# A change to a kernel

A Trainium2 kernel in Tile for eight cores. Each change is traced through the code before it is run; then its result is given, and at the end why.

## The inputs

From the reference program:

~~~python
D_MODEL = 1024
BATCH = 1
SEQ = 2048
DEPTH = 1
SSM_WIDTH = 512
SSM_GROUP = 16
SSM_GROUPS = SSM_WIDTH // SSM_GROUP
SSM_STATE = 64
ATT_HEADS = 8
ATT_HEAD_DIM = 64
ATT_WIDTH = ATT_HEADS * ATT_HEAD_DIM
KV_LATENT = 128
IDX_HEADS = 4
IDX_HEAD_DIM = 64
TOPK_MAX = 256
Q_BLOCK = 128
FFN_HIDDEN = ((-(-8 * D_MODEL // 3) + 255) // 256) * 256
IN_SIZES = (SSM_WIDTH, ATT_WIDTH, KV_LATENT, IDX_HEADS * IDX_HEAD_DIM, IDX_HEAD_DIM, IDX_HEADS, D_MODEL, D_MODEL)
D_IN = sum(IN_SIZES)
EPS = 1e-6
kernel_name = "hybrid_s5_dsa_swiglu_adaln"
~~~

The reference program's inputs, by name, type and shape, before any split over the cores:

~~~text
x: bfloat16 [1, 2048, 1024]
c: bfloat16 [1, 1024]
w_mod: bfloat16 [1, 1024, 6144]
b_mod: bfloat16 [1, 6144]
norm1_g: bfloat16 [1, 1024]
w_in: bfloat16 [1, 1024, 3524]
ssm_a_re: bfloat16 [1, 32, 64]
ssm_a_im: bfloat16 [1, 32, 64]
ssm_log_dt: bfloat16 [1, 32]
ssm_b_re: bfloat16 [1, 32, 64, 16]
ssm_b_im: bfloat16 [1, 32, 64, 16]
ssm_c_re: bfloat16 [1, 32, 16, 64]
ssm_c_im: bfloat16 [1, 32, 16, 64]
ssm_d: bfloat16 [1, 512]
w_ssm_glu: bfloat16 [1, 512, 2048]
b_ssm_glu: bfloat16 [1, 2048]
kv_norm_g: bfloat16 [1, 128]
idx_k_norm_g: bfloat16 [1, 64]
w_uk: bfloat16 [1, 128, 8, 64]
w_uv: bfloat16 [1, 128, 8, 64]
w_attn_proj: bfloat16 [1, 512, 1024]
w_out: bfloat16 [1, 1024, 1024]
norm2_g: bfloat16 [1, 1024]
w_ffn_gate: bfloat16 [1, 1024, 2816]
w_ffn_up: bfloat16 [1, 1024, 2816]
w_ffn_down: bfloat16 [1, 2816, 1024]
final_g: bfloat16 [1024]
~~~

## The kernel

This version passes the check below. Parts that the changes do not touch are left out, as marked.

~~~python
import math
import numpy as np
import concourse.bass as bass
from concourse import mybir
from concourse.replica_groups import PhysicalAddress, get_dma_mask_from_physical, logical_to_physical_core_id
F32 = mybir.dt.float32
BF16 = mybir.dt.bfloat16
F16 = mybir.dt.float16
ACT = mybir.ActivationFunctionType
OP = mybir.AluOpType
AX = mybir.AxisListType
CORES = ("core_a", "core_b", "hbm")
GROUPS = [list(range(8))]
EPS = 1e-6
NEG = -1.0e30
MAGIC = 12582912.0
TWO_PI = 2.0 * math.pi
D, HID, TOPK = 1024, 2816, 256
C_XS, C_Q, C_IX, C_GA = 0, 512, 1024, 1476
N_IX = 452
SPAN = 2.0 ** 13
ACC = 2.0 ** -14
DELTA = SPAN * 2.0 ** -31
QS = 256.0
NEG_S = -3.0 * SPAN
RLB = 5
NIT = 16
NST = 8
NITA = 15
RING = 6
NPRE = 4
NO_A = (2, 3, 9, 13)
def input_shard_spec():
    return {
        "w_mod": (None, None, CORES),
        "b_mod": (None, CORES),
    }
def kernel(tc, ins, outs):
    nc = tc.nc
    out = outs[0]
    vec, act, pool, pe, sp = nc.vector, nc.scalar, nc.gpsimd, nc.tensor, nc.sync
    import contextlib
    st = contextlib.ExitStack()
    with st:
        cst = st.enter_context(tc.sbuf_pool(name="cst", bufs=1))
        sml = st.enter_context(tc.sbuf_pool(name="sml", bufs=2))
        wk = st.enter_context(tc.sbuf_pool(name="wk", bufs=2))
        big = st.enter_context(tc.sbuf_pool(name="big", bufs=1))
        ring = st.enter_context(tc.sbuf_pool(name="ring", bufs=1))
        phase = contextlib.ExitStack()
        st.enter_context(phase)
        def newpool(name):
            phase.close()
            return phase.enter_context(tc.sbuf_pool(name=name, bufs=1, reuse_waits="tile"))
        er = newpool("er")
        ps = st.enter_context(tc.psum_pool(name="ps", bufs=4))
        pl = st.enter_context(tc.psum_pool(name="pl", bufs=2))
        def T(shape, dt, name, p=cst, **kw):
            return p.tile(list(shape), dt, name=name, **kw)
        def mmps(name="mm"):
            return ps.tile([128, 512], F32, name=name, tag="mm")
        def allgather(dst, src, stream=None):
            with tc.collective(replica_groups=GROUPS, shared_outs=[dst], sems=1, stream=stream) as cc:
                (r,) = cc.sems
                n = len(src.shape) - 1
                f = " ".join("abcd"[:n])
                inc = cc.remote_dma_broadcast_einops(dst, src, remote_sem=r, repeat=f"R p {f} -> S p R {f}")
                cc.wait_inc(r, inc, acquire=[dst])
        def alltoall(dst, src, stream=None):
            with tc.collective(replica_groups=GROUPS, shared_outs=[dst], sems=1, stream=stream) as cc:
                (r,) = cc.sems
                inc = cc.remote_dma_broadcast_einops(
                    dst, src, remote_sem=r, rearrange="R (S c) f -> S (R c) f", sizes={"S": 8, "R": 8})
                cc.wait_inc(r, inc, acquire=[dst])
        ET = mybir.EngineType
        start = contextlib.ExitStack()
        start.enter_context(tc.manual_schedule(engines={ET.PE, ET.Activation, ET.DVE, ET.Pool, ET.SP}))
        crw = T([8, 128], BF16, "crw")
        sp.dma_start(crw[:], ins["c"][0].rearrange("(k p) -> k p", p=128))
        pid = sp.partition_id()
        lvals = nc.inline_tensor(np.repeat(np.arange(8, dtype=np.float32)[:, None], 128, 1).reshape(8, 128, 1))
        lval = T([128, 1], F32, "lval")
        sp.dma_start(lval[:], lvals[bass.ds(pid, 1)].rearrange("o p f -> (o p) f"))
        wmod = T([128, 8, 768], BF16, "wmod", er, tag="w0")
        wmv = ins["w_mod"][0].rearrange("(k p) n -> p k n", p=128)
        sp.dma_start(wmod[:, 0:4], wmv[:, 0:4])
        act.dma_start(wmod[:, 4:8], wmv[:, 4:8])
        x_sb = T([128, 2, D], BF16, "x_sb", big)
        xv = ins["x"][0].rearrange("(t j l) d -> l j t d", l=8, j=128)
        sp.dma_start(x_sb[:], xv[bass.ds(pid, 1)].rearrange("o j t d -> (o j) t d"))
        def wview(name, c0=None, c1=None):
            v = ins[name][0]
            if c0 is not None:
                v = v[:, c0:c1]
            return v.rearrange("(k p) n -> p k n", p=128)
        wix = T([128, 8, N_IX], BF16, "wix", er)
# ... lines 97 to 100 left out
        mhalf = T([128, 8], F32, "mhalf")
# ... lines 102 to 111 left out
        def bcast(ap_1d, n, name):
            t = T([128, n], BF16, name)
            pool.dma_start(t[:], ap_1d.unsqueeze(0).broadcast_to([128, n]))
            return t
        gc = bcast(ins["kv_norm_g"][0], 128, "gc")
        gk = bcast(ins["idx_k_norm_g"][0], 64, "gk")
        def pt_(name, shape=(128, 4), p=cst):
            return T(list(shape), F32, name, p)
        def ptt(o, a, b, op):
            pool.tensor_tensor(out=o, in0=a, in1=b, op=op)
        def pts(o, a, s1, s2, o1, o2=None):
            if o2 is None:
                pool.tensor_scalar(o, a, s1, None, op0=o1)
            else:
                pool.tensor_scalar(o, a, s1, s2, op0=o1, op1=o2)
        pool.memset(wix[:, 0, 0:1], 0.0)
        sp.dma_start(wix[:], wview("w_in", C_IX, C_IX + N_IX))
        def mine(name, pat):
            v = ins[name][0].rearrange("(g s) " + pat + " -> s g " + pat, s=8)
            return v[bass.ds(pid, 1)].rearrange("o g " + pat + " -> (o g) " + pat)
# ... lines 132 to 150 left out
        idb = T([128, 128], BF16, "idb")
# ... lines 152 to 158 left out
        def rsqrt_pool(dst, src, w):
            pool.tensor_tensor(out=dst, in0=src, in1=mhalf[:, 0:w], op=OP.pow)
        tp = ps.tile([128, 512], BF16, name="tp", tag="mm")
# ... lines 162 to 180 left out
        for kh in range(2):
            pm = pl.tile([128, 1024], F32, name="pm", tag="pb")
# ... lines 183 to 187 left out
        tp2 = ps.tile([128, 512], BF16, name="tp2", tag="mm")
# ... lines 189 to 192 left out
        pvec = T([128, 46], F32, "pvec")
# ... lines 194 to 226 left out
        act.activation(dtv[:], ldt[:], ACT.Exp)
        def wtile(name, shape, view, after=None, eng=vec):
            t = T(shape, BF16, name, ring, tag="w", bufs=RING)
            if after is not None:
                eng.tensor_copy(t[:, 0, 0:1], after)
            sp.dma_start(t[:], view)
            return t
# ... lines 234 to 238 left out
        m24 = T([128, 24], BF16, "m24")
# ... lines 240 to 247 left out
        pts_ = [pl.tile([128, 1024], F32, name="pix", tag="pb") for _ in range(2)]
        trs = {}
        def xtrans(t):
            for k in range(8):
                if t == 0 and k % 2 == 0:
                    tx = mmps("tx")
                    trs[k], trs[k + 1] = tx[:, 0:256], tx[:, 256:512]
                pe.transpose(trs[k][:, 128 * t:128 * t + 128], xn[:, t, 128 * k:128 * k + 128], idf[:])
        def proj(k):
            for t in range(2):
                for i, u in enumerate((uh, ul)):
                    pe.matmul(pts_[t][:, 0:N_IX], lhsT=u[:, k, 128 * t:128 * t + 128], rhs=wix[:, k, :],
                              start=(k == 0 and i == 0), stop=(k == 7 and i == 1))
# ... lines 261 to 266 left out
        NP = 9
# ... lines 268 to 277 left out
        are, aim = svec[:, 0:4], svec[:, 4:8]
# ... lines 279 to 292 left out
        def outer(o, v, w):
            ptt(o, v.unsqueeze(1).broadcast_to([128, 4, NP]), w.unsqueeze(2).broadcast_to([128, 4, NP]), OP.mult)
# ... lines 295 to 334 left out
        def xs_proj(gp, g2):
            if g2 == 0:
                pxs.append(mmps("px"))
            g = 2 * gp + g2
            for k in range(8):
                pe.matmul(pxs[gp][:, 256 * g2:256 * g2 + 256], lhsT=wxs[:, k, 128 * g:128 * g + 128], rhs=uh[:, k, :], start=(k == 0), stop=(k == 7))
        def xs_copy(gp):
            act.copy(xst[:, 2 * gp:2 * gp + 2, :].rearrange("p a b -> p (a b)"), pxs[gp][:])
# ... lines 343 to 355 left out
        def q_squares(t):
            for h in range(4):
                act.activation(jq[:, 0:64], pts_[t][:, 128 + 64 * h:192 + 64 * h], ACT.Square, accum_out=s8[:, t, h:h + 1])
        q_squares(0)
        def inv_norm(t):
            vec.tensor_scalar(s8[:, t], s8[:, t], 1e-30, None, op0=OP.add)
            rsqrt_pool(r8[:, t], s8[:, t], 4)
        kth = ps.tile([128, 1024], F16, name="kth", tag="mm")
# ... lines 364 to 377 left out
        KT = T([128, 8, 256], F16, "KT", big, tag="KT")
# ... lines 379 to 386 left out
        def q_ops(t):
# ... lines 388 to 392 left out
            def tr(src, dst):
                th = ps.tile([128, 512], F16, name="thq", tag="mm")
                for h in range(4):
                    pe.transpose(th[:, 128 * h:128 * h + 128], src[:, h].rearrange("p a b -> p (a b)"), idh[:])
                return lambda: act.copy(dst[:, :, 128 * t:128 * t + 128], th[:].rearrange("p (h q) -> p h q", h=4))
# ... lines 398 to 403 left out
        wrow = T([128, 2, 4], F32, "wrow")
        wa = T([128, 2, 4], F32, "wa", sml)
        wsum = T([128, 2], F32, "wsum", sml)
        wn = T([128, 2, 4], F32, "wn", sml)
        lo = T([128, 2], F32, "lo", sml)
        qa[0]()
        qa[1]()
# ... lines 411 to 421 left out
        for t in range(2):
            act.activation(cnf[:, t], pts_[t][:, 0:128], ACT.Copy, scale=rc_[:, t:t + 1])
        pool.tensor_tensor(out=kvs[:, 256:512].rearrange("p (t c) -> p t c", t=2), in0=cnf[:], in1=gc[:].unsqueeze(1).broadcast_to([128, 2, 128]), op=OP.mult)
        vec.tensor_reduce(out=wsum[:], in_=wa[:], axis=AX.X, op=OP.add, apply_absolute_value=True)
        vec.tensor_scalar(wsum[:], wsum[:], gkm[:, 0:1], 8.5, op0=OP.mult, op1=OP.mult)
        vec.tensor_scalar(wsum[:], wsum[:], 1e-30, None, op0=OP.add)
        vec.reciprocal(wsum[:], wsum[:])
        for t in range(2):
            vec.tensor_scalar(wrow[:, t, :], wa[:, t, :], wsum[:, t:t + 1], SPAN * ACC / QS, op0=OP.mult, op1=OP.mult)
        wgv, wuv_ = wview("w_ffn_gate"), wview("w_ffn_up")
        wdv = ins["w_ffn_down"][0].rearrange("(k p) n -> p k n", p=128)
        ptab = nc.inline_tensor(np.repeat((2.0 ** -np.arange(NIT + 1, dtype=np.float32))[None], 128, 0))
        pw2 = T([128, NIT + 1], F32, "pw2")
        sp.dma_start(pw2[:], ptab[:, :])
        idx9 = T([128, 9], F32, "idx9")
        pool.iota(idx9[:], pattern=[[2, 9]], base=0, channel_multiplier=0, allow_small_or_imprecise_dtypes=True)
# ... lines 438 to 440 left out
        md = newpool("md")
        tiles = ((accA, 128, 1024), (accB, 256, 2048))
        steps = [0]
        def score(t, h, r0, on_pool=False):
            acc, n, tot = tiles[t]
            rs_ = 512 // n
            steps[0] += 1
            pi = mmps("pi")[:] if steps[0] % 2 else pl.tile([128, 1024], F32, name="pi", tag="pb")[:, 0:512]
            kr = KT[:, r0:r0 + rs_, 0:n]
            pe.matmul(pi, lhsT=qhT[:, h, 128 * t:128 * t + 128], rhs=kr, start=True, stop=False)
            pe.matmul(pi, lhsT=qlT[:, h, 128 * t:128 * t + 128], rhs=kr, start=False, stop=True)
            av = acc[:, r0:r0 + rs_, :].rearrange("p r j -> p (r j)")
            if on_pool:
                rl = T([128, 4, 256], F32, "rlp", md, tag=("lnr", "Ep")[h % 2])[:, 0:2].rearrange("p a b -> p (a b)")
                act.activation(rl, pi, ACT.Relu)
                pool.tensor_scalar(rl, rl, wrow[:, t, h:h + 1], None, op0=OP.mult)
                pool.tensor_tensor(out=av, in0=av, in1=rl, op=OP.add)
            else:
                rl = T([128, 512], F32, "rl", md, tag="rl", bufs=RLB)
                act.activation(rl[:], pi, ACT.Relu)
                vec.scalar_tensor_tensor(out=av, in0=rl[:], scalar=wrow[:, t, h:h + 1], in1=av, op0=OP.mult, op1=OP.add)
        todo = [(0, h, r0) for h in range(4) for r0 in (0, 4)] + [(1, h, 4) for h in range(4)]
        todo += [(1, h, r0) for h in range(4) for r0 in (0, 2)]
        def score_n(n):
            for _ in range(n):
                score(*todo.pop(0))
        crt = pt_("crt", (128, 2, 4, 16), p=md)
        crn = pt_("crn", (128, 2, 4, 16), p=md)
        def ctab(i):
            tcp = ps.tile([128, 512], BF16, name="tcp", tag="mm")
            pe.transpose(tcp[:, 0:64], crow[:, i].rearrange("p a b -> p (a b)"), idb[0:64, 0:64])
            act.copy(crt[:, i].rearrange("p g c -> p (g c)"), tcp[:, 0:64])
            act.mul(crn[:, i].rearrange("p g c -> p (g c)"), tcp[:, 0:64], -1.0)
        score_n(3)
        cth = ps.tile([128, 1024], F16, name="cth", tag="mm")
        for t in range(2):
            pe.transpose(cth[:, 128 * t:128 * t + 128], kvs[:, 256 + 128 * t:384 + 128 * t], idh[:])
        act.copy(kvs[:, 0:256], cth[:, 0:256])
        kv = T([128, 8, 512], F16, "kv", big)
        allgather(kv[:], kvs[:])
        cT = kv[:, :, 0:256]
        cN = kv[:, :, 256:512].rearrange("p r (t c) -> p r t c", t=2)
        wg = [wtile(f"wg{i}", [128, 8, 512], wview("w_in", C_GA + 512 * i, C_GA + 512 * (i + 1)), kvs[:, 0:1]) for i in range(4)]
        lng = T([128, 2, 4, 256], F32, "lng", md)
        nio = pt_("nio", (128, 256), p=md)
# ... lines 486 to 488 left out
        for hf in range(2):
            ptt(trg[:, 2 * hf:2 * hf + 2], trg[:, 2 * hf:2 * hf + 2], mg[:, hf].unsqueeze(1).broadcast_to([128, 2, 4, NP]), OP.mult)
        ptt(lb[:], lb[:], mg[:, 1, :, 1].unsqueeze(1).broadcast_to([128, 2, 4]), OP.mult)
        m8 = pt_("m8", p=md)
        pool.tensor_copy(m8[:], mg[:, 1, :, 8])
# ... lines 494 to 505 left out
        score_n(1)
        qb_copies = [qb[3](), qb[4]()]
        score_n(1)
        qb_copies[0]()
        score_n(2)
        qb_copies[1]()
        score_n(1)
        for h in range(4):
            todo.insert(2 * h + 1, (1, h, 6))
        score_n(4)
        xs_copy(1)
        score_n(4)
        ctab(0)
        score_n(3)
        ctab(1)
        score_n(5)
        accs = [a[:].rearrange("p r j -> p (r j)") for a in (accA, accB)]
        cst_t = lng
        jkA = T([128, 1024], BF16, "jkA", md, tag="rl", bufs=RLB)
        def tiny(name, w=1):
            return T([128, w], F32, name, sml, tag=name, bufs=2)
        def countA(neg_thr, c, jk=jkA):
            act.activation(jk[:], accs[0], ACT.Sign, scale=1.0 / ACC, bias=neg_thr, accum_out=c)
        cs2 = T([128, 2, 2], F32, "cs2", sml)
        for e in range(2):
            countA(nedge[:, e:e + 1], cs2[:, e, 0:1])
        act.activation(lng[:, 0], lng[:, 1], ACT.Identity, bias=actc[:, 0:1])
        lnrs = {}
        for hf in (0, 1):
            lnrs[hf] = T([128, 4, 256], F32, f"lnr{hf}", md, tag=("lnr", "Ep")[hf])
            act.activation(lnrs[hf][:], lng[:, hf], ACT.Identity, bias=actc[:, 1:2])
            act.activation(lnrs[hf][:], lnrs[hf][:], ACT.Identity, bias=actc[:, 2:3])
        lm1 = pt_("lm1", p=md)
        pts(lm1[:], lb[:, 0], -1.0, None, OP.add)
# ... lines 540 to 549 left out
        def bc16(a):
            return a.unsqueeze(2).broadcast_to([128, 4, 16])
        bbr = pt_("bbr", (128, 4, 16), p=md)
        bbi = pt_("bbi", (128, 4, 16), p=md)
# ... lines 554 to 560 left out
        WET = T([128, 4, 8, 16], BF16, "WET", md)
        WSWT = T([128, 4, 8, 16], BF16, "WSWT", md)
        WY = T([128, 4, 9, 16], BF16, "WY", md)
        WY2 = T([128, 4, 9, 16], BF16, "WY2", md)
        def pair(dst, n, terms, op):
            os_ = []
            for q, (kd, coef) in enumerate(terms):
                o = T([128, 4, 9, 16], F32, f"pr{q}", md, tag=f"pr{q}")
                ptt(o[:, :, 0:n, :], coef.unsqueeze(2).broadcast_to([128, 4, n, 16]),
                    trg[:, kd, :, 0:n].unsqueeze(3).broadcast_to([128, 4, n, 16]), OP.mult)
                os_.append(o[:, :, 0:n, :])
            ptt(dst[:], os_[0], os_[1], op)
        pair(WET, 8, ((0, bbr[:]), (1, bbi[:])), OP.subtract)
        X = T([128, 4, 256], BF16, "X", big, tag="X")
        alltoall(X[:].rearrange("p g j -> p (g j)"), xst[:].rearrange("p g j -> p (g j)"))
        pair(WSWT, 8, ((1, bbr[:]), (0, bbi[:])), OP.add)
        for hf in (0, 1):
            ptt(lng[:, hf], lng[:, hf], lnrs[hf][:], OP.subtract)
        pair(WY, 9, ((2, crt[:, 0]), (3, crt[:, 1])), OP.subtract)
        def f_cst():
            act.activation(cst_t[:], lng[:], ACT.Sin, scale=TWO_PI)
        CTt, STt = cst_t[:, 0], cst_t[:, 1]
        wide = T([128, 2048], F32, "wide", md)
        w16 = wide[:].bitcast(F16)
        y16, j16 = w16[:, 0:2048], w16[:, 2048:4096]
        def countB(thr, c):
            vec.tensor_scalar(j16, y16, thr, None, op0=OP.is_ge, op1=OP.add, accum_out=c)
        wukT = T([128, 4, 128], BF16, "wukT", md)
        qT = T([128, 4, 256], F16, "qT", md, tag="zc")
        qlat = T([128, 8, 256], F16, "qlat", big)
        qlv = qlat[:].rearrange("p (a b) j -> p a b j", b=2)
        def f_wuk():
            tw = ps.tile([128, 512], BF16, name="tw", tag="mm")
            for hp in range(4):
                pe.transpose(tw[:, 128 * hp:128 * hp + 128], wuk[:, 128 * hp:128 * hp + 128], idb[:])
            act.copy(wukT[:].rearrange("p a b -> p (a b)"), tw[:])
        pqs = {}
        def f_q(gp):
            pq = mmps("pq")
            for g2 in range(2):
                hp = 2 * gp + g2
                for k in range(8):
                    pe.matmul(pq[:, 256 * g2:256 * g2 + 256], lhsT=wq[:, k, 128 * hp:128 * hp + 128], rhs=uh[:, k, :],
                              start=(k == 0), stop=(k == 7))
            pqs[gp] = pq
        def f_qc(gp):
            act.copy(qT[:, 2 * gp:2 * gp + 2, :].rearrange("p a b -> p (a b)"), pqs[gp][:])
        def f_ql(h2, hh):
            pa = mmps("pqa")
            for i in range(2):
                hp = 2 * hh + i
                pe.matmul(pa[:, 256 * i:256 * i + 256], lhsT=wukT[64 * h2:64 * h2 + 64, hp, :],
                          rhs=qT[64 * h2:64 * h2 + 64, hp, :], start=True, stop=True)
            act.mul(qlv[:, 2 * hh:2 * hh + 2, h2, :], pa[:].rearrange("p (a j) -> p a j", a=2), 0.125)
        sga = T([128, 8, 256], BF16, "sga", big, tag="qhl")
        sgb = T([128, 8, 256], BF16, "sgb", big)
        pgs = {}
        def f_gmm(i):
            pgs[i] = pg = pl.tile([128, 1024], F32, name="pg", tag="pb")
            for f in range(4):
                for k in range(8):
                    pe.matmul(pg[:, 256 * f:256 * f + 256], lhsT=wg[i][:, k, 128 * f:128 * f + 128], rhs=uh[:, k, :],
                              start=(k == 0), stop=(k == 7))
        def f_gev(i):
            dst = (sga, sgb)[i // 2]
            act.activation(dst[:, 4 * (i % 2):4 * (i % 2) + 4, :].rearrange("p a b -> p (a b)"), pgs[i][:], ACT.Sigmoid)
        gbc = T([128, 3, D], BF16, "gbc", big)
        mrow = T([24, 128], BF16, "mrow")
        def f_row():
            tpm = ps.tile([128, 512], BF16, name="tpm", tag="mm")
            pe.transpose(tpm[0:24, 0:128], m24[:], idb[:])
            act.copy(mrow[:], tpm[0:24, 0:128])
            scr = nc.dram_tensor("gate_rows", [3, D], BF16).ap()
            sp.dma_start(scr.rearrange("i (k p) -> (i k) p", p=128), mrow[:])
            sp.dma_start(gbc[:], scr.unsqueeze(0).broadcast_to([128, 3, D]))
        wes, wps = {}, {}
        def f_we(src, nm):
            dst = T([128, 4, 128], BF16, nm, md, tag="wsw" if nm == "WSW" else nm)
            wes[nm] = dst
            tt_ = ps.tile([128, 512], BF16, name="tt_", tag="mm")
            for g in range(4):
                pe.transpose(tt_[:, 128 * g:128 * g + 128], src[:, g].rearrange("p l c -> p (l c)"), idb[:])
            wps[nm] = tt_
        def f_wec(nm):
            act.copy(wes[nm][:].rearrange("p g m -> p (g m)"), wps[nm][:])
        ss = {}
        WT = T([128, 4, 128], BF16, "WT", md)
        def f_toep():
            fpad = T([128, 4, 240], BF16, "fpad", md)
            ypad = T([128, 4, 256], BF16, "ypad", md)
            ss["pads"] = (fpad, ypad)
            pair(WY2, 9, ((3, crn[:, 0]), (2, crn[:, 1])), OP.add)
            pool.memset(fpad[:], 0.0)
            pool.memset(ypad[:], 0.0)
            ss["dgd"] = dgd = T([128, 4, 128], BF16, "dgd", md, tag="dgd")
            for g in range(4):
                pts(dgd[:, g, :], idf[:], svec[:, 8 + g:9 + g], None, OP.mult)
            pool.tensor_copy(fpad[:, :, 112:128], WET[:, :, 7, :])
            pool.tensor_copy(ypad[:, :, 128:256], WY[:, :, 0:8, :].rearrange("p g l c -> p g (l c)"))
        def f_ptz():
            (fpad, ypad), dgd = ss["pads"], ss["dgd"]
            ptz = pl.tile([128, 1024], F32, name="ptz", tag="pb")
            for g in range(4):
                for l in range(8):
                    pe.matmul(ptz[:, 128 * g:128 * g + 128], lhsT=fpad[:, g, 112 - 16 * l:240 - 16 * l],
                              rhs=ypad[:, g, 128 - 16 * l:256 - 16 * l], start=(l == 0), stop=False)
                pe.matmul(ptz[:, 128 * g:128 * g + 128], lhsT=idb[:], rhs=dgd[:, g, :], start=False, stop=True)
            act.copy(WT[:].rearrange("p g m -> p (g m)"), ptz[:, 0:512])
        def f_ep(gp):
            if gp == 0:
                ss["Ep"] = T([128, 4, 256], F32, "Ep", md, tag="Ep")
                ss["Zs"] = T([128, 4, 256], F32, "Zs", md, tag="lnr")
                pool.memset(ss["Zs"][:, :, 0:1], 0.0)
            pe1, pe2 = mmps("pe1"), mmps("pe2")
            for g2 in range(2):
                g = 2 * gp + g2
# ... lines 677 to 679 left out
            t1 = T([128, 512], F32, "t1", md, tag="rl", bufs=RLB)
            ev = ss["Ep"][:, sl].rearrange("p a b -> p (a b)")
            vec.tensor_tensor(out=ev, in0=pe1[:], in1=CTt[:, sl].rearrange("p a b -> p (a b)"), op=OP.mult)
            vec.tensor_tensor(out=t1[:], in0=pe2[:], in1=STt[:, sl].rearrange("p a b -> p (a b)"), op=OP.mult)
            ptt(ev, ev, t1[:], OP.add)
        def f_zs(gp):
            Ep, Zs = ss["Ep"], ss["Zs"]
            for g in (2 * gp, 2 * gp + 1):
                vec.tensor_tensor_scan(out=Zs[:, g, 1:256], data0=m8[:, g:g + 1].broadcast_to([128, 255]), data1=Ep[:, g, 0:255],
                                       initial=0.0, op0=OP.mult, op1=OP.add)
            if gp == 0:
                ss["zc"] = T([128, 4, 256], BF16, "zc", md, tag="zc")
                ss["zsn"] = T([128, 4, 256], BF16, "zsn", md, tag="zsn")
                pool.memset(ss["zc"][:, :, 0:1], 0.0)
                pool.memset(ss["zsn"][:, :, 0:1], 0.0)
            sl = slice(2 * gp, 2 * gp + 2)
            ptt(ss["zc"][:, sl, 1:256], Zs[:, sl, 1:256], CTt[:, sl, 0:255], OP.mult)
            ptt(ss["zsn"][:, sl, 1:256], Zs[:, sl, 1:256], STt[:, sl, 0:255], OP.mult)
        gy = T([128, 4, 256], BF16, "gy", big, tag="xst")
        def f_y(gp):
            py = mmps("py")
            for g2 in range(2):
                g = 2 * gp + g2
                o = py[:, 256 * g2:256 * g2 + 256]
                pe.matmul(o, lhsT=WT[:, g, :], rhs=X[:, g, :], start=True, stop=False)
                pe.matmul(o, lhsT=WY[:, g, 1:9, :].rearrange("p l c -> p (l c)"), rhs=ss["zc"][:, g, :], start=False, stop=False)
                pe.matmul(o, lhsT=WY2[:, g, 1:9, :].rearrange("p l c -> p (l c)"), rhs=ss["zsn"][:, g, :], start=False, stop=True)
            act.activation(gy[:, 2 * gp:2 * gp + 2, :].rearrange("p a b -> p (a b)"), py[:], ACT.Gelu_apprx_tanh)
        from functools import partial as P_
        fill = {0: [P_(f_qc, 0)], 1: [P_(f_qc, 1)], 2: [P_(f_wec, "WE"), f_cst], 3: [P_(f_wec, "WSW"), P_(f_gev, 0)],
                4: [P_(f_ql, 0, 0), P_(f_ep, 0), P_(f_ep, 1), f_toep, P_(f_gmm, 2)], 5: [P_(f_gev, 1), P_(f_gmm, 3)], 6: [],
                7: [P_(f_zs, 0)], 8: [P_(f_zs, 1)], 9: [P_(f_gev, 2), P_(f_ql, 0, 1)],
                10: [f_ptz], 11: [P_(f_gev, 3)], 12: [P_(f_ql, 1, 0), P_(f_ql, 1, 1)], 13: [P_(f_y, 0)], 14: [P_(f_y, 1)]}
        f_row()
        f_wuk()
        for gp in range(2):
            f_q(gp)
        f_we(WET, "WE")
        f_gmm(0)
        f_we(WSWT, "WSW")
        f_gmm(1)
        ttA = tiny("ttA")
        vec.tensor_scalar(y16, accs[1], 1.0 / ACC, None, op0=OP.mult)
        for e in range(2):
            countB(edges[e], cs2[:, e, 1:2])
        ge, lt_ = tiny("ge", 4), tiny("lt_", 4)
        lo2, hi2, wd2 = (tiny(nm, 2) for nm in ("lo2", "hi2", "wd2"))
        csf = cs2[:].rearrange("p e t -> p (e t)")
        vec.tensor_tensor(out=lt_[:], in0=csf, in1=cut4[:], op=OP.is_lt)
        vec.tensor_tensor(out=ge[:], in0=csf, in1=cut4[:], op=OP.is_ge)
        for m6_, on, big_ in ((m6lo, lt_, NEG), (m6hi, ge, -NEG)):
# ... lines 731 to 733 left out
        vec.tensor_tensor(out=wd2[:], in0=hi2[:], in1=lo2[:], op=OP.subtract)
        wts = [T([128, NIT + 1], F32, f"wt{t}", sml, bufs=1) for t in range(2)]
        wt1 = wts[1]
        tt1 = tiny("ttB")
        vec.scalar_tensor_tensor(out=tt1[:], in0=wd2[:, 1:2], scalar=0.5, in1=lo2[:, 1:2], op0=OP.mult, op1=OP.add)
        vec.scalar_tensor_tensor(out=ttA[:], in0=wd2[:, 0:1], scalar=-0.5, in1=lo2[:, 0:1], op0=OP.mult, op1=OP.subtract)
# ... lines 740 to 743 left out
        itA = [0]
        def stepA_count(jk=jkA):
            state[0][2] = tiny("cA")
            countA(state[0][0][:, 0:1], state[0][2][:], jk)
        def stepA():
            stepA_count()
            sg = tiny("sgA")
            act.activation(sg[:], state[0][2][:], ACT.Sign, scale=-1.0, bias=cutA[:, 0:1])
            itA[0] += 1
            nt = tiny("ntA")
            act.activation(nt[:], sg[:], ACT.Identity, scale=state[0][1][:, itA[0]:itA[0] + 1], bias=state[0][0][:, 0:1])
            state[0][0] = nt
        def stepA_less():
            wt = state[0][1]
            dl = tiny("dlA")
            vec.tensor_scalar(dl[:], state[0][2][:], cuts[0], wt[:, itA[0]:itA[0] + 1], op0=OP.is_lt, op1=OP.mult)
            state[0][2] = dl
            itA[0] += 1
        def stepA_move():
            if itA[0] < NITA:
                nt = tiny("ntA")
                vec.scalar_tensor_tensor(out=nt[:], in0=state[0][2][:], scalar=state[0][1][:, itA[0]:itA[0] + 1], in1=state[0][0][:],
                                         op0=OP.subtract, op1=OP.add)
                state[0][0] = nt
        for i in range(NIT):
            tt, wt = state[1]
            ib = i % NST
            ix = ib if ib == NST - 1 else ib + 1
            c = tiny("cB")
            countB(tt, c[:])
            stepping = i not in NO_A and itA[0] < NITA
            if stepping:
                stepA()
            dl = tiny("dlB")
            vec.tensor_scalar(dl[:], c[:], cuts[1], wt[:, ib:ib + 1], op0=OP.is_ge, op1=OP.mult)
            tn = tiny("ttB")
            vec.scalar_tensor_tensor(out=tn[:], in0=dl[:], scalar=wt[:, ix:ix + 1], in1=tt, op0=OP.subtract, op1=OP.add)
            state[1][0] = tn[:]
            if ib == NST - 1:
# ... lines 783 to 797 left out
                if i + 1 < NIT:
                    wt = T([128, NIT + 1], F32, "wtB", sml, bufs=1)
                    vec.tensor_scalar(wt[:], pw2[:], w2[:, 0:1], 0.5, op0=OP.mult, op1=OP.mult)
                    loB = l2[:]
# ... lines 802 to 805 left out
            for fn in fill.get(i, ()):
                fn()
        mbA = T([128, 1024], BF16, "mbA", big)
        mbB = T([128, 2048], BF16, "mbB", big)
        mbs = (mbA, mbB)
        counts = {}
        def finish(t):
            tot = 1024 * (t + 1)
            if t == 0:
                loA = tiny("loA")
                vec.scalar_tensor_tensor(out=loA[:], in0=state[0][0][:], scalar=-1.0, in1=state[0][2][:], op0=OP.mult, op1=OP.subtract)
                state[0] = [loA, state[0][1][:, NITA - 1:NITA]]
            lo, wd_ = state[t]
            nhi = tiny(f"nhi{t}")
            vec.tensor_scalar(nhi[:], lo[:], -1.0, wd_[:, 0:1], op0=OP.mult, op1=OP.subtract)
            hi = tiny(f"hi{t}")
            vec.tensor_scalar(hi[:], lo[:], wd_[:, 0:1], ACC, op0=OP.add, op1=OP.mult)
            low = tiny(f"low{t}")
            vec.scalar_tensor_tensor(out=low[:], in0=wd_[:, 0:1], scalar=-0.5, in1=lo[:], op0=OP.mult, op1=OP.add)
            c = tiny(f"ch{t}", t + 1)
            def count(i):
                jk = jkA if t == 1 else T([128, 1024], BF16, "jkC", at, tag="hn", bufs=2)
                act.activation(jk[:], accs[t][:, 1024 * i:1024 * i + 1024], ACT.Sign, scale=1.0 / ACC, bias=nhi[:, 0:1], accum_out=c[:, i:i + 1])
            counts[t] = count
            if t == 1:
                y = wide
                vec.scalar_tensor_tensor(out=y[:], in0=accs[t], scalar=hi[:, 0:1], in1=accs[t], op0=OP.is_ge, op1=OP.subtract, reverse1=True)
            else:
                y = T([128, 1024], F32, "yA", big, tag="KT")
                pool.tensor_scalar(y[:], accs[t], hi[:, 0:1], NEG, op0=OP.is_ge, op1=OP.mult)
                pool.tensor_tensor(out=y[:], in0=y[:], in1=accs[t], op=OP.add)
            yield
            if t == 0:
                count(0)
            rk = tiny(f"rk{t}")
            pool.tensor_scalar(rk[:], c[:, 0:1], -1.0, 2.0 * TOPK - 2.5 - tot, op0=OP.mult, op1=OP.add)
            if t == 1:
                pool.tensor_tensor(out=rk[:], in0=rk[:], in1=c[:, 1:2], op=OP.subtract)
            pool.tensor_scalar(rk[:], rk[:], 16.0, None, op0=OP.min)
            oh = tiny(f"oh{t}", 9)
            pool.tensor_scalar(oh[:], idx9[:], rk[:, 0:1], None, op0=OP.subtract)
            pool.tensor_tensor(out=oh[:], in0=oh[:], in1=oh[:], op=OP.mult)
            if t == 0:
                yield
            v9 = tiny(f"v9{t}", 9)
            vec.memset(v9[:, 8:9], NEG)
            vec.max(out=v9[:, 0:8], in_=y[:, 0:tot])
            yield
            thr = tiny(f"thr{t}")
            sel = tiny(f"sel{t}", 9)
            vec.scalar_tensor_tensor(out=sel[:], in0=oh[:], scalar=1.0, in1=v9[:], op0=OP.is_lt, op1=OP.mult, accum_out=thr[:])
            if t == 0:
                yield
            vec.scalar_tensor_tensor(out=thr[:], in0=low[:], scalar=ACC, in1=thr[:], op0=OP.mult, op1=OP.max)
            if t == 0:
                yield
            vec.tensor_scalar(mbs[t][:], accs[t], thr[:, 0:1], NEG, op0=OP.is_lt, op1=OP.mult)
        stepA_count()
        finB = finish(1)
        next(finB)
        counts[1](0)
        counts[1](1)
        warm = tiny("warm")
        act.activation(warm[:], mhalf[:, 0:1], ACT.Exp)
        stepA_less()
        stepA_move()
        wglu = [wtile(f"wglu{i}", [128, 2, 2048], wview("w_ssm_glu")[:, 2 * i:2 * i + 2, :]) for i in range(2)]
        wap = wtile("wap", [128, 4, 1024], wview("w_attn_proj"))
        wo = [wtile(f"wo{i}", [128, 4, 1024], wview("w_out")[:, 4 * i:4 * i + 4, :]) for i in range(2)]
        GY = T([128, 4, 256], BF16, "GY", big, tag="X")
        alltoall(GY[:].rearrange("p g j -> p (g j)"), gy[:].rearrange("p g j -> p (g j)"))
        yss = T([128, 8, 256], BF16, "yss", big)
        hb = T([128, 8], F32, "hb")
        pool.tensor_scalar(hb[:], pvec[:, 38:46], 0.5, None, op0=OP.mult)
        next(finB)
        def glu(f):
            pv = mmps("pv")
            for half in range(2):
                for g in range(4):
                    c0 = 1024 * half + 128 * f
                    pe.matmul(pv[:, 256 * half:256 * half + 256], lhsT=wglu[g // 2][:, g % 2, c0:c0 + 128], rhs=GY[:, g, :],
                              start=(g == 0), stop=(g == 3))
            sg = T([128, 256], F32, "sg", wk, tag="w", bufs=11)
            act.activation(sg[:], pv[:, 256:512], ACT.Tanh, scale=0.5, bias=hb[:, f:f + 1])
            sv = T([128, 256], F32, "sv", wk, tag="w", bufs=11)
            act.activation(sv[:], pv[:, 0:256], ACT.Identity, bias=pvec[:, 30 + f:31 + f])
            svs[f] = (sg, sv)
        svs = {}
        def glu_gate(f):
            sg, sv = svs.pop(f)
            pool.tensor_scalar(sg[:], sg[:], 0.5, 0.5, op0=OP.mult, op1=OP.add)
            pool.tensor_tensor(out=sv[:], in0=sg[:], in1=sv[:], op=OP.mult)
            pool.tensor_tensor(out=yss[:, f, :], in0=sv[:], in1=sga[:, f, :], op=OP.mult)
        def logits_half(n, hf):
            t, h = heads[n]
            w = (128, 256)[t]
            rsl = 512 // w
            pb = pl.tile([128, 1024], F32, name="pb", tag="pb")
            for q2 in range(2):
                r0 = (hf * 2 + q2) * rsl
                pe.matmul(pb[:, 512 * q2:512 * q2 + 512], lhsT=qlat[:, h, 128 * t:128 * t + 128],
                          rhs=cT[:, r0:r0 + rsl, 0:w], start=True, stop=True)
            hs[n].setdefault("pb", []).append(pb)
        heads = [(t, h) for t in (1, 0) for h in range(8)]
        hs = [{} for _ in heads]
        logits_half(0, 0)
        logits_half(0, 1)
        for f in range(4):
            glu(f)
            glu_gate(f)
            if f == 1:
                stepA_count()
        for _ in finB:
            pass
        stepA_less()
        stepA_move()
        for f in range(4, 8):
            glu(f)
        at = newpool("at")
        attT = T([128, 4, 256], BF16, "attT", big)
        pairs, oTs = {}, {}
        def a_mask(n):
            t, h = heads[n]
            o = hs[n]["o"] = 1024 * (n % 2) if t == 0 else 0
            ng = hs[n - 1]["ng"] if o else T([128, 2048], F32, "ng", at, tag="ng", bufs=2)
            m0 = -NEG
            for hf, pb in enumerate(hs[n]["pb"]):
                m1 = T([128, 1], F32, "m1", sml, tag="m1", bufs=6)
                vec.tensor_tensor_reduce(out=ng[:, o + 1024 * hf:o + 1024 * hf + 1024], in0=pb[:], in1=mbs[t][:, 1024 * hf:1024 * hf + 1024],
                                         scale=-1.0, scalar=m0, op0=OP.add, op1=OP.min, accum_out=m1[:])
                m0 = m1[:, 0:1]
            hs[n].update(ng=ng, m=m0)
        def a_exp(n):
            t, h = heads[n]
            tot = 1024 * (t + 1)
            if n % 2 == 0:
                pairs[n // 2] = dict(Z=T([128, 2], F32, "Z", sml, tag="Z", bufs=3), PT=T([128, 16, 2, 128], F16, "PT", at, tag="PT", bufs=2))
            o = hs[n]["o"]
            P = hs[n - 1]["P"] if o else T([128, 2048], F16, "P", at, tag="P", bufs=2)
            act.activation(P[:, o:o + tot], hs[n]["ng"][:, o:o + tot], ACT.Exp, scale=-1.0, bias=hs[n]["m"],
                           accum_out=pairs[n // 2]["Z"][:, n % 2:n % 2 + 1])
            hs[n]["P"] = P
        def a_trans(n):
            t, h = heads[n]
            hs[n]["tr"] = []
            for k8 in range(t + 1):
                tr = ps.tile([128, 8, 128], F16, name="tr", tag="mm")
                o = hs[n]["o"] + 1024 * k8
                for j in range(8):
                    pe.transpose(tr[:, j, :], hs[n]["P"][:, o + 128 * j:o + 128 * j + 128], idh[:])
                hs[n]["tr"].append(tr)
        def a_evict(n, dve=False):
            t, h = heads[n]
            for k8, tr in enumerate(hs[n]["tr"]):
                o = pairs[n // 2]["PT"][:, 8 * k8:8 * k8 + 8, n % 2, :]
                if dve or (k8 if t == 1 else n % 2) == 0:
                    vec.tensor_copy(o, tr[:])
                else:
                    act.copy(o, tr[:])
        def a_sums(p):
            z = pairs[p]
            vec.reciprocal(z["Z"][:], z["Z"][:])
            dgz = T([128, 2, 128], F16, "dgz", sml)
            for i in range(2):
                pool.tensor_scalar(dgz[:, i, :], idh[:], z["Z"][:, i:i + 1], None, op0=OP.mult)
            z["dgz"] = dgz
        def a_bcast(p):
            z = pairs[p]
            z["pz"] = pz = mmps("pz")
            pe.matmul(pz[:, 0:256], lhsT=ones_h[:], rhs=z["dgz"][:].rearrange("p h q -> p (h q)"), start=True, stop=True)
            z["zb"] = T([128, 256], F32, "zb", at, tag="zb", bufs=2)
        def a_zcopy(p):
            z = pairs[p]
            act.copy(z["zb"][:], z["pz"][:, 0:256])
        def a_values(p):
            t = heads[2 * p][0]
            z = pairs[p]
            nkt = 8 * (t + 1)
            z["po"] = po = mmps("po")
            for kt in range(nkt):
                cw = cN[:, kt, 0, :] if t == 0 else cN[:, kt // 2, kt % 2, :]
                pe.matmul(po[:, 0:256], lhsT=cw, rhs=z["PT"][:, kt].rearrange("p h q -> p (h q)"), start=(kt == 0), stop=(kt == nkt - 1))
        def a_scale(p):
            t = heads[2 * p][0]
            z = pairs[p]
            if t not in oTs:
                oTs[t] = T([128, 8, 128], F16, "oT", at, tag="oT", bufs=2)
            zb = z["zb"]
            h0 = heads[2 * p][1]
            vec.tensor_tensor(out=oTs[t][:, h0:h0 + 2, :].rearrange("p h q -> p (h q)"), in0=z["po"][:, 0:256], in1=zb[:], op=OP.mult)
        def a_out(t):
            pu = mmps("pu")
            for h in range(8):
                pe.matmul(pu[64 * (h % 2):64 * (h % 2) + 64, 128 * (h // 2):128 * (h // 2) + 128],
                          lhsT=wuv[:, 64 * h:64 * h + 64], rhs=oTs[t][:, h, :], start=True, stop=True)
            act.copy(attT[:, :, 128 * t:128 * t + 128], pu[:].rearrange("p (a q) -> p a q", a=4))
        mg_ = T([128, 8, 256], BF16, "mrg", at)
        h = T([128, 2, D], F32, "h", big, tag="accB")
        u2s = [T([128, 4, 256], BF16, "u2a", big, tag="KT"), T([128, 4, 256], BF16, "u2b", big, tag="qhl")]
        def u2(k, c0, c1):
            return u2s[k // 4][:, k % 4, c0:c1]
        ms = {}
        def f32tmp():
            return T([128, 1024], F32, "tg", at, tag="tg")
        def m_pp(t):
            ms["pp"] = {f: mmps("pp") for f in ((0, 4, 6) if t == 0 else (0, 4))}
            for f in range(8):
                f0 = max(i for i in ms["pp"] if i <= f)
                for k in range(4):
                    pe.matmul(ms["pp"][f0][:, 128 * (f - f0):128 * (f - f0) + 128], lhsT=wap[:, k, 128 * f:128 * f + 128], rhs=attT[:, k, 128 * t:128 * t + 128],
                              start=(k == 0), stop=(k == 3))
        def m_mix(t):
            tmp = f32tmp()
            ts_ = slice(128 * t, 128 * t + 128)
            tv = tmp[:].rearrange("p (f q) -> p f q", f=8)
            for i, pp in ms["pp"].items():
                n = 4 if i == 0 or t == 1 else 2
                fs = slice(i, i + n)
                vec.tensor_tensor(out=tv[:, fs], in0=pp[:, 0:128 * n].rearrange("p (f q) -> p f q", f=n), in1=sgb[:, fs, ts_], op=OP.mult)
                (pool if i == 0 or t == 1 else vec).tensor_tensor(out=mg_[:, fs, ts_], in0=tv[:, fs], in1=yss[:, fs, ts_], op=OP.add)
        def m_wo(t, c0, c1):
            b0 = 512 * (c0 // 512) if t == 1 else c0
            if c0 == b0:
                ms[t, b0] = pl.tile([128, 1024], F32, name="pw", tag="pb") if t == 1 else mmps("pw")
            for k in range(8):
                pe.matmul(ms[t, b0][:, c0 - b0:c1 - b0], lhsT=mg_[:, k, 128 * t:128 * t + 128],
                          rhs=wo[k // 4][:, k % 4, c0:c1], start=(k == 0), stop=(k == 7))
        def m_res(t, c0, c1):
            if c0 == 0:
                ms["v", t] = T([128, 2], F32, "r2v", sml, tag=f"r2v{t}")
            cs = slice(c0, c1)
            vec.tensor_tensor(out=h[:, t, cs], in0=ms[t, c0][:, 0:c1 - c0], in1=gbc[:, 0, cs], op=OP.mult)
            (pool if t == 1 else vec).tensor_tensor(out=h[:, t, cs], in0=h[:, t, cs], in1=x_sb[:, t, cs], op=OP.add)
        def m_sq(t, q, c0, c1):
            sqh = T([128, 768], BF16, "sqh", at, tag="sqh")
            act.activation(sqh[:, 0:c1 - c0], h[:, t, c0:c1], ACT.Square, scale=D ** -0.5, accum_out=ms["v", t][:, q:q + 1])
        def m_norm(t):
            v = ms["v", t]
            vec.tensor_scalar(v[:, 0:1], v[:, 0:1], v[:, 1:2], EPS, op0=OP.add, op1=OP.add)
            r = T([128, 1], F32, "r2", sml, tag=f"r2r{t}")
            rsqrt_pool(r[:], v[:, 0:1], 1)
            hn = T([128, D], BF16, "hn", at, tag="hn", bufs=2)
            if t == 1:
                act.activation(hn[:], h[:, t, :], ACT.Copy, scale=r[:, 0:1])
            else:
                vec.tensor_scalar(hn[:], h[:, t, :], r[:, 0:1], None, op0=OP.mult)
            ms["hn"] = hn
        def m_u2t(t):
            ms["tu"] = []
            for a in range(2):
                tu = ps.tile([128, 512], BF16, name="tu", tag="mm")
                for k in range(4):
                    pe.transpose(tu[:, 128 * k:128 * k + 128], ms["hn"][:, 512 * a + 128 * k:512 * a + 128 * k + 128], idb[:])
                ms["tu"].append(tu)
        def m_u2e(t):
            for k in range(8):
                o, i_ = u2(k, 128 * t, 128 * t + 128), ms["tu"][k // 4][:, 128 * (k % 4):128 * (k % 4) + 128]
                if (k >= 4) != (t == 1):
                    act.activation(o, i_, ACT.Identity, scale=a2[:, k:k + 1], bias=shift2[:, k:k + 1])
                else:
                    vec.tensor_scalar(o, i_, a2[:, k:k + 1], shift2[:, k:k + 1], op0=OP.mult, op1=OP.add)
        def gup(ch):
            w = T([128, 2, 8, 256], BF16, "wgu", ring, tag="w", bufs=RING)
            sp.dma_start(w[:, 0], wgv[:, :, 256 * ch:256 * ch + 256])
            sp.dma_start(w[:, 1], wuv_[:, :, 256 * ch:256 * ch + 256])
            return w
# ... lines 1072 to 1145 left out
        def ffn1(i):
            pf = mmps("pf")
            for q in range(2):
                for k in range(8):
                    pe.matmul(pf[:, 128 * q:128 * q + 128], lhsT=wgu[i // 2][:, q, k, 128 * (i % 2):128 * (i % 2) + 128],
                              rhs=u2(k, 128, 256), start=(k == 0), stop=(k == 7))
            sl_ = T([128, 256], F32, "sl_", wk, tag="w", bufs=11)
            act.activation(sl_[:, 0:128], pf[:, 0:128], ACT.Silu)
            act.copy(sl_[:, 128:256], pf[:, 128:256])
            pool.tensor_tensor(out=hid1[:, i, :], in0=sl_[:, 0:128], in1=sl_[:, 128:256], op=OP.mult)
# ... lines 1156 to 1232 left out
        def phys(arm, r):
            return logical_to_physical_core_id(arm.logical - arm.logical % 8 + r, arm.node_id_4)
# ... lines 1235 to 1257 left out
~~~

## The check

Each version is built for the chip and then run in the instruction-level simulator with its race detector on. The run must end, and the outputs must be finite and agree with the reference within bounds. A version can fail by a data race, a semaphore race, a deadlock, NaN or inf, wrong values, a read of memory that it has not written, or a refusal by the build. The simulator fills memory that was never written with NaN and refuses most reads of bytes that still belong to an earlier tile. Tile gives a tile its slot at its first write; tiles of one tag take their slots in the order in which the code first writes them, while other ready work may be reordered; a deadlock over slots is found when the kernel is built.

## Change 1, to the kernel above

~~~diff
--- before.py
+++ after.py
@@ -29,7 +29,7 @@
 NITA = 15
 RING = 6
 NPRE = 4
-NO_A = (2, 3, 9, 13)
+NO_A = (2, 3, 11, 12)
 def input_shard_spec():
     return {
         "w_mod": (None, None, CORES),
@@ -466,6 +466,21 @@
                 score(*todo.pop(0))
         crt = pt_("crt", (128, 2, 4, 16), p=md)
         crn = pt_("crn", (128, 2, 4, 16), p=md)
+        wukT = T([128, 4, 128], BF16, "wukT", md)
+        def f_wuk():
+            tw = ps.tile([128, 512], BF16, name="tw", tag="mm")
+            for hp in range(4):
+                pe.transpose(tw[:, 128 * hp:128 * hp + 128], wuk[:, 128 * hp:128 * hp + 128], idb[:])
+            act.copy(wukT[:].rearrange("p a b -> p (a b)"), tw[:])
+        gbc = T([128, 3, D], BF16, "gbc", big)
+        mrow = T([24, 128], BF16, "mrow")
+        def f_row():
+            tpm = ps.tile([128, 512], BF16, name="tpm", tag="mm")
+            pe.transpose(tpm[0:24, 0:128], m24[:], idb[:])
+            act.copy(mrow[:], tpm[0:24, 0:128])
+            scr = nc.dram_tensor("gate_rows", [3, D], BF16).ap()
+            sp.dma_start(scr.rearrange("i (k p) -> (i k) p", p=128), mrow[:])
+            sp.dma_start(gbc[:], scr.unsqueeze(0).broadcast_to([128, 3, D]))
         def ctab(i):
             tcp = ps.tile([128, 512], BF16, name="tcp", tag="mm")
             pe.transpose(tcp[:, 0:64], crow[:, i].rearrange("p a b -> p (a b)"), idb[0:64, 0:64])
@@ -518,6 +533,8 @@
         ctab(0)
         score_n(3)
         ctab(1)
+        f_row()
+        f_wuk()
         score_n(5)
         accs = [a[:].rearrange("p r j -> p (r j)") for a in (accA, accB)]
         cst_t = lng
@@ -577,6 +594,7 @@
         for hf in (0, 1):
             ptt(lng[:, hf], lng[:, hf], lnrs[hf][:], OP.subtract)
         pair(WY, 9, ((2, crt[:, 0]), (3, crt[:, 1])), OP.subtract)
+        pair(WY2, 9, ((3, crn[:, 0]), (2, crn[:, 1])), OP.add)
         def f_cst():
             act.activation(cst_t[:], lng[:], ACT.Sin, scale=TWO_PI)
         CTt, STt = cst_t[:, 0], cst_t[:, 1]
@@ -585,15 +603,9 @@
         y16, j16 = w16[:, 0:2048], w16[:, 2048:4096]
         def countB(thr, c):
             vec.tensor_scalar(j16, y16, thr, None, op0=OP.is_ge, op1=OP.add, accum_out=c)
-        wukT = T([128, 4, 128], BF16, "wukT", md)
         qT = T([128, 4, 256], F16, "qT", md, tag="zc")
         qlat = T([128, 8, 256], F16, "qlat", big)
         qlv = qlat[:].rearrange("p (a b) j -> p a b j", b=2)
-        def f_wuk():
-            tw = ps.tile([128, 512], BF16, name="tw", tag="mm")
-            for hp in range(4):
-                pe.transpose(tw[:, 128 * hp:128 * hp + 128], wuk[:, 128 * hp:128 * hp + 128], idb[:])
-            act.copy(wukT[:].rearrange("p a b -> p (a b)"), tw[:])
         pqs = {}
         def f_q(gp):
             pq = mmps("pq")
@@ -624,15 +636,6 @@
         def f_gev(i):
             dst = (sga, sgb)[i // 2]
             act.activation(dst[:, 4 * (i % 2):4 * (i % 2) + 4, :].rearrange("p a b -> p (a b)"), pgs[i][:], ACT.Sigmoid)
-        gbc = T([128, 3, D], BF16, "gbc", big)
-        mrow = T([24, 128], BF16, "mrow")
-        def f_row():
-            tpm = ps.tile([128, 512], BF16, name="tpm", tag="mm")
-            pe.transpose(tpm[0:24, 0:128], m24[:], idb[:])
-            act.copy(mrow[:], tpm[0:24, 0:128])
-            scr = nc.dram_tensor("gate_rows", [3, D], BF16).ap()
-            sp.dma_start(scr.rearrange("i (k p) -> (i k) p", p=128), mrow[:])
-            sp.dma_start(gbc[:], scr.unsqueeze(0).broadcast_to([128, 3, D]))
         wes, wps = {}, {}
         def f_we(src, nm):
             dst = T([128, 4, 128], BF16, nm, md, tag="wsw" if nm == "WSW" else nm)
@@ -649,7 +652,6 @@
             fpad = T([128, 4, 240], BF16, "fpad", md)
             ypad = T([128, 4, 256], BF16, "ypad", md)
             ss["pads"] = (fpad, ypad)
-            pair(WY2, 9, ((3, crn[:, 0]), (2, crn[:, 1])), OP.add)
             pool.memset(fpad[:], 0.0)
             pool.memset(ypad[:], 0.0)
             ss["dgd"] = dgd = T([128, 4, 128], BF16, "dgd", md, tag="dgd")
@@ -706,12 +708,39 @@
                 pe.matmul(o, lhsT=WY2[:, g, 1:9, :].rearrange("p l c -> p (l c)"), rhs=ss["zsn"][:, g, :], start=False, stop=True)
             act.activation(gy[:, 2 * gp:2 * gp + 2, :].rearrange("p a b -> p (a b)"), py[:], ACT.Gelu_apprx_tanh)
         from functools import partial as P_
+        yss = T([128, 8, 256], BF16, "yss", big)
+        hb = T([128, 8], F32, "hb")
+        wglu = []
+        warm = T([128, 1], F32, "warm", sml)
+        def f_wglu():
+            wglu.extend(wtile(f"wglu{i}", [128, 2, 2048], wview("w_ssm_glu")[:, 2 * i:2 * i + 2, :]) for i in range(2))
+        def f_exch():
+            act.activation(warm[:], mhalf[:, 0:1], ACT.Exp)
+            ss["GY"] = GY = T([128, 4, 256], BF16, "GY", big, tag="X")
+            alltoall(GY[:].rearrange("p g j -> p (g j)"), gy[:].rearrange("p g j -> p (g j)"))
+            pool.tensor_scalar(hb[:], pvec[:, 38:46], 0.5, None, op0=OP.mult)
+        def glu(f):
+            pv = mmps("pv")
+            for half in range(2):
+                for g in range(4):
+                    c0 = 1024 * half + 128 * f
+                    pe.matmul(pv[:, 256 * half:256 * half + 256], lhsT=wglu[g // 2][:, g % 2, c0:c0 + 128], rhs=ss["GY"][:, g, :],
+                              start=(g == 0), stop=(g == 3))
+            sg = T([128, 256], F32, "sg", wk, tag="w", bufs=11)
+            act.activation(sg[:], pv[:, 256:512], ACT.Tanh, scale=0.5, bias=hb[:, f:f + 1])
+            sv = T([128, 256], F32, "sv", wk, tag="w", bufs=11)
+            act.activation(sv[:], pv[:, 0:256], ACT.Identity, bias=pvec[:, 30 + f:31 + f])
+            svs[f] = (sg, sv)
+        svs = {}
+        def glu_gate(f):
+            sg, sv = svs.pop(f)
+            pool.tensor_scalar(sg[:], sg[:], 0.5, 0.5, op0=OP.mult, op1=OP.add)
+            pool.tensor_tensor(out=sv[:], in0=sg[:], in1=sv[:], op=OP.mult)
+            pool.tensor_tensor(out=yss[:, f, :], in0=sv[:], in1=sga[:, f, :], op=OP.mult)
         fill = {0: [P_(f_qc, 0)], 1: [P_(f_qc, 1)], 2: [P_(f_wec, "WE"), f_cst], 3: [P_(f_wec, "WSW"), P_(f_gev, 0)],
-                4: [P_(f_ql, 0, 0), P_(f_ep, 0), P_(f_ep, 1), f_toep, P_(f_gmm, 2)], 5: [P_(f_gev, 1), P_(f_gmm, 3)], 6: [],
-                7: [P_(f_zs, 0)], 8: [P_(f_zs, 1)], 9: [P_(f_gev, 2), P_(f_ql, 0, 1)],
-                10: [f_ptz], 11: [P_(f_gev, 3)], 12: [P_(f_ql, 1, 0), P_(f_ql, 1, 1)], 13: [P_(f_y, 0)], 14: [P_(f_y, 1)]}
-        f_row()
-        f_wuk()
+                4: [P_(f_ql, 0, 0), P_(f_ep, 0), P_(f_ep, 1), P_(f_ql, 0, 1), P_(f_gmm, 2), f_toep], 5: [P_(f_gev, 1), P_(f_ql, 1, 0), P_(f_ql, 1, 1), P_(f_gmm, 3)], 6: [P_(f_zs, 0)],
+                7: [P_(f_zs, 1)], 8: [P_(f_gev, 2), f_ptz], 10: [P_(f_gev, 3), f_wglu], 11: [P_(f_y, 0)],
+                12: [P_(f_y, 1), f_exch], 14: [P_(glu, 0), P_(glu_gate, 0)], 15: [P_(glu, 1), P_(glu_gate, 1)]}
         for gp in range(2):
             f_q(gp)
         f_we(WET, "WE")
@@ -860,42 +889,14 @@
             if t == 0:
                 yield
             vec.tensor_scalar(mbs[t][:], accs[t], thr[:, 0:1], NEG, op0=OP.is_lt, op1=OP.mult)
-        stepA_count()
+        stepA()
         finB = finish(1)
         next(finB)
         counts[1](0)
         counts[1](1)
-        warm = tiny("warm")
-        act.activation(warm[:], mhalf[:, 0:1], ACT.Exp)
-        stepA_less()
-        stepA_move()
-        wglu = [wtile(f"wglu{i}", [128, 2, 2048], wview("w_ssm_glu")[:, 2 * i:2 * i + 2, :]) for i in range(2)]
         wap = wtile("wap", [128, 4, 1024], wview("w_attn_proj"))
         wo = [wtile(f"wo{i}", [128, 4, 1024], wview("w_out")[:, 4 * i:4 * i + 4, :]) for i in range(2)]
-        GY = T([128, 4, 256], BF16, "GY", big, tag="X")
-        alltoall(GY[:].rearrange("p g j -> p (g j)"), gy[:].rearrange("p g j -> p (g j)"))
-        yss = T([128, 8, 256], BF16, "yss", big)
-        hb = T([128, 8], F32, "hb")
-        pool.tensor_scalar(hb[:], pvec[:, 38:46], 0.5, None, op0=OP.mult)
         next(finB)
-        def glu(f):
-            pv = mmps("pv")
-            for half in range(2):
-                for g in range(4):
-                    c0 = 1024 * half + 128 * f
-                    pe.matmul(pv[:, 256 * half:256 * half + 256], lhsT=wglu[g // 2][:, g % 2, c0:c0 + 128], rhs=GY[:, g, :],
-                              start=(g == 0), stop=(g == 3))
-            sg = T([128, 256], F32, "sg", wk, tag="w", bufs=11)
-            act.activation(sg[:], pv[:, 256:512], ACT.Tanh, scale=0.5, bias=hb[:, f:f + 1])
-            sv = T([128, 256], F32, "sv", wk, tag="w", bufs=11)
-            act.activation(sv[:], pv[:, 0:256], ACT.Identity, bias=pvec[:, 30 + f:31 + f])
-            svs[f] = (sg, sv)
-        svs = {}
-        def glu_gate(f):
-            sg, sv = svs.pop(f)
-            pool.tensor_scalar(sg[:], sg[:], 0.5, 0.5, op0=OP.mult, op1=OP.add)
-            pool.tensor_tensor(out=sv[:], in0=sg[:], in1=sv[:], op=OP.mult)
-            pool.tensor_tensor(out=yss[:, f, :], in0=sv[:], in1=sga[:, f, :], op=OP.mult)
         def logits_half(n, hf):
             t, h = heads[n]
             w = (128, 256)[t]
@@ -910,15 +911,13 @@
         hs = [{} for _ in heads]
         logits_half(0, 0)
         logits_half(0, 1)
-        for f in range(4):
+        for f in range(2, 4):
             glu(f)
             glu_gate(f)
-            if f == 1:
-                stepA_count()
+            if f == 2:
+                stepA()
         for _ in finB:
             pass
-        stepA_less()
-        stepA_move()
         for f in range(4, 8):
             glu(f)
         at = newpool("at")
~~~

### Trace

1. The diff, hunk by hunk.
- `NO_A` becomes `(2, 3, 11, 12)`.
- `wukT`, `f_wuk`, `gbc`, `mrow` and `f_row` are defined earlier. `f_row()` and `f_wuk()` run after `ctab(1)` and before `score_n(5)` (PSUM tag "mm", SP queue).
- `pair(WY2, ...)` moves from `f_toep` to just after `pair(WY, ...)` (Pool, tags pr0/pr1).
- `yss`, `hb`, `wglu`, `warm`, `glu` and `glu_gate` are defined before the loop. New `f_wglu` (ring tag "w") and `f_exch` (GY on tag "X", alltoall) are added.
- `fill` is rescheduled.
- After the loop, `stepA_count`/`stepA_less`/`stepA_move` becomes `stepA()`, twice. `glu` now runs 2..3 there, then 4..7.

2. Does the A search keep its number of steps? Sixteen trips less four in `NO_A` give 12 steps before and after, so `itA` leaves the loop at 12. The old tail ran count, less and move twice, reaching 14; the new one calls `stepA()` twice, also 14. `finish(0)` uses column `NITA - 1` = 14 and needs `state[0][2]` to hold a `dl`. The 15th count with `stepA_less` is in neither version's printed lines, so it lies in left-out lines (1072-1145 is the likely place). It would rewrite `state[0][2]` before use.

3. Is the move the same value? The old one has `dl = wt[k]*(c < cut)` and `nt = tt + dl - wt[k+1]`. With halving widths that is `tt + wt[k+1]` when c is below the cut and `tt - wt[k+1]` otherwise. `stepA` computes Sign(cutA - c) times `wt[k+1]` plus `tt`, the same two values. The loop already takes 12 steps this way against the same threshold column. Tags cA, sgA and ntA have two buffers and each step reads only the preceding `nt`, so the rotation holds.

4. Early `f_row` and `f_wuk`. `m24` is made near line 240, and `idb` earlier. `wuk` is defined in a left-out line, so its place cannot be read. It is a 2-D weight slice, and the left-out blocks between the old and new call sites sit in coefficient arithmetic or inside `f_ep`. PSUM: `tpm` and `tw` each take an "mm" slot and are copied out by ACT at once, ahead of the next `score` Relu on ACT. PE never needs a fifth live "mm" tile. Parity in `score` depends on `steps`, which is not touched. On SP, the `gate_rows` store waits for `mrow` and the `gbc` load for the store; neither needs a later instruction.

5. `WY2` early. Its operands are `crn`, written by both `ctab` calls, and `trg`, already read by the pairs before it. The tile `WY2` is created before `pair` is defined. The pr0/pr1 order stays WET, WSWT, WY, WY2, all on Pool, and each reuse follows the earlier `ptt`. Its first reader, `f_y`, is at trip 11.

6. PSUM "mm" in the loop. Entering trip 0 the four slots hold pq0, pq1, WE and WSW, evicted by ACT in trips 0, 1, 2 and 3. In trip 4, pqa(0,0) takes slot 0, pe1 and pe2 of `f_ep(0)` slots 1 and 2, and pe1 of `f_ep(1)` slot 3. The next pe2 takes slot 0 after `act.mul`. Then pqa(0,1) takes slot 1 after DVE's product with CTt. Could ACT hold up that DVE product? CTt comes from `f_cst` at trip 2, earlier on ACT. In trip 5, pqa(1,0) and pqa(1,1) follow slots 2 and 3 likewise. Part of `f_ep` is left out, but its DVE reads are printed. No cycle appears.

7. PSUM "pb", two slots. pg0 and pg1 fill them. `f_gev(0)` at trip 3 frees the first for pg2 in trip 4, and `f_gev(1)` at trip 5 precedes `f_gmm(3)`. At trip 8, `f_gev(2)` stands before `f_ptz`, so ptz gets pg2's slot, then its copy frees it. pg3 goes at trip 10. After the loop `logits_half` takes two free slots.

8. Tag "zc": qT and zc share one buffer. All four `f_ql` pairs, (0,0), (0,1), (1,0) and (1,1), now run by trip 5; the memset of zc comes at trip 6. The last qT read therefore precedes the first zc write in program order. `f_toep` (trip 4) sets `pads` and `dgd` before `f_ptz` (trip 8), which fills WT before `f_y` (trip 11). `f_zs` at 6 and 7 follows `f_ep`.

9. Ring "w". wglu0 and wglu1 are loaded at trip 10, then wap, wo0 and wo1 after the loop: the same first-write order. The six or so earlier holders seen (wg0..3, and wq and wxs if in the ring) are last read by `f_gmm(3)` at trip 5 or before, so SP is not left waiting on a later reader. `wglu` is filled at 10 and first indexed at 14.

10. The exchange. GY takes X's buffer at trip 12, after both `f_y` calls, the last X readers. The release of X depends on all its accessors, and the collective's ready signals guard peers' writes into it. gy is wholly written by the two Gelu evictions before the alltoall reads it. Each core sends only after its own gy, and nothing ahead of the send waits on GY, so no cross-core cycle forms. The printed collectives keep the order kv, X, GY.

11. Early `glu`. At trip 14 PE waits for GY and ACT then waits for PE, which only stalls `stepA` at trip 15. `hb` is written on Pool in `f_exch`, `ss["GY"]` is set there, and `sga` is complete at trip 5. The wk tag "w" has 11 buffers; glu 0..3 pair with their gates, and 4..7 hold eight. `yss` rows 0 to 3 are each written once, two in the loop and two after it. PSUM is read by ACT only, never Pool. Were the active table sets wrong, results would be garbage: the Trainium skill's ScalarE page says the back end places a load before every activation that needs one, so mixing Gelu, Exp, Sign and Tanh costs time only.

12. Weighing. The riskiest new access is GY landing in X's buffer inside the loop. It is closed by `P_(f_y, 1), f_exch`, in that order, with the release tied to X's readers. The remaining doubt lies in left-out lines: the 15th step, where `wuk` is defined, and any later use of the bare name `GY`. The forecast is that the version passes.

Verdict before the run: it passes the check (chance of passing: 85 in 100).

### Result

The version passed the check.

## Why change 1 passed

A near version deadlocked:

~~~text
concourse.bass_interp.DeadlockException: Deadlock detected!
Tile zc_1214 (needed by I-1216, InstMemset from kernel.py::695) is waiting for a slot of tag 'zc' (without tag= or offset=, a tile's tag is its name) of pool 'md' (bufs=1); all of that tag's slots are held by qT_885.
Tile wgu_2048 (needed by I-2049, InstDMACopy from kernel.py::1068) is waiting for a slot of tag 'w' of pool 'ring' (bufs=6); all of that tag's slots are held by wap_1470, wglu0_1333, wglu1_1335, wgu_2008, wo0_1472, wo1_1474.
If the tiles on a line above must be live at the same time, raise bufs= for their tag or give some of them another tag.
[cut]
~~~

From that version to this one:

~~~diff
--- before.py
+++ after.py
@@ -739,7 +739,7 @@
             pool.tensor_tensor(out=yss[:, f, :], in0=sv[:], in1=sga[:, f, :], op=OP.mult)
         fill = {0: [P_(f_qc, 0)], 1: [P_(f_qc, 1)], 2: [P_(f_wec, "WE"), f_cst], 3: [P_(f_wec, "WSW"), P_(f_gev, 0)],
-                4: [P_(f_ql, 0, 0), P_(f_ep, 0), P_(f_ep, 1), P_(f_gmm, 2), f_toep], 5: [P_(f_gev, 1), P_(f_gmm, 3)], 6: [P_(f_zs, 0)],
-                7: [P_(f_zs, 1), P_(f_ql, 0, 1)], 8: [P_(f_gev, 2), f_ptz], 9: [P_(f_ql, 1, 0)], 10: [P_(f_gev, 3), f_wglu], 11: [P_(f_y, 0)],
-                12: [P_(f_y, 1), P_(f_ql, 1, 1), f_exch], 14: [P_(glu, 0), P_(glu_gate, 0)], 15: [P_(glu, 1), P_(glu_gate, 1)]}
+                4: [P_(f_ql, 0, 0), P_(f_ep, 0), P_(f_ep, 1), P_(f_ql, 0, 1), P_(f_gmm, 2), f_toep], 5: [P_(f_gev, 1), P_(f_ql, 1, 0), P_(f_ql, 1, 1), P_(f_gmm, 3)], 6: [P_(f_zs, 0)],
+                7: [P_(f_zs, 1)], 8: [P_(f_gev, 2), f_ptz], 10: [P_(f_gev, 3), f_wglu], 11: [P_(f_y, 0)],
+                12: [P_(f_y, 1), f_exch], 14: [P_(glu, 0), P_(glu_gate, 0)], 15: [P_(glu, 1), P_(glu_gate, 1)]}
         for gp in range(2):
             f_q(gp)
~~~

The tightest place is tag "zc". `qT` and `zc` share its single buffer, so `pool.memset(ss["zc"][:, :, 0:1], 0.0)` in `f_zs(0)` cannot be placed until every read of `qT` by `f_ql` is done. This version puts `f_ql` (0,0) and (0,1) in trip 4 and (1,0) and (1,1) in trip 5. `f_zs(0)` follows in trip 6, so the last `qT` read precedes the first `zc` write in the code.

The near version kept `f_zs(0)` in trip 6 but ran `f_ql(0, 1)` in 7, `f_ql(1, 0)` in 9 and `f_ql(1, 1)` in 12. Its message names that slot: `zc_1214`, needed by the memset I-1216, waits for `qT_885`. The cycle is likely completed by `f_y`, which multiplies by `ss["zc"]` in trips 11 and 12, ahead of `f_ql(1, 1)` on the PE queue. PE then waits for a memset that waits for a later PE read. The `wgu_2048` line is likely downstream.

The kernel before the change also wrote `zc` (trip 7) before the last `f_ql` (trip 12). There `f_y` came in 13 and 14, after every `qT` read, so PE could go on. With `qT` and `zc` sharing one buffer, moving `f_y` to 11 and 12 makes it necessary to move `f_ql(1, 0)` and `f_ql(1, 1)`, which stood in trip 12, ahead of it. The rule is that a tag with one buffer passes to its next tile only after the last reader of the old one; it comes from the code and the message.

On a chip. No chip run of this version is shown, and a pass in the simulator leaves that open.

The trace in hindsight. The forecast was right. Step 8 decided it: "The last qT read therefore precedes the first zc write in program order", which is exactly the order the near version lacks. Step 12 ranked GY in X's buffer as the riskiest access; the near run points at "zc" instead, though step 8 had closed it. Steps 2, 4 and 9 rested partly on left-out lines: the 15th A step, where `wuk` is defined, and which weights held the ring; "six or so earlier holders" was a guess. The pass settles that those lines and any later use of the bare name `GY` do not break the build or the check.

To carry over. When work is moved between trips and two tiles share a one-buffer tag, check that every reader of the old tile comes, on its in-order engine, before any instruction that needs the new tile's first write.
